# A change to a kernel

A Trainium2 kernel in raw Bass. Each change is traced through the code before it is run; then its result is given, and at the end why.

## The inputs

From the reference program:

~~~python
D_MODEL = 1024
BATCH = 1
SEQ = 256
DEPTH = 2
N_MIXERS = 2
N_HEADS = 16
HEAD_DIM = D_MODEL // N_HEADS
D_ATTN = N_HEADS * HEAD_DIM
DILATED_GROUPS = ((128, 1), (512, 4), (2048, 16))
N_GROUPS = len(DILATED_GROUPS)
BLOCK = 128
D_FF = 7 * D_MODEL // 2
N_EXPERTS = 8
TOP_K = 2
RMS_EPS = 1e-6
kernel_name = 'hybrid_dilated_stickbreaking_moe'
_drawn_inputs = setup_inputs
def setup_inputs(seed: int = 0) -> dict:
    key = jax.random.key(seed)
    ks = jax.random.split(key, 14)
    n_a = (DEPTH + 1) // 2
    n_b = DEPTH // 2
    def w(k, shape, fan_in):
        return jax.random.normal(k, shape, jnp.float32) * (fan_in ** -0.5)
    return {
        'x': jax.random.normal(ks[0], (BATCH, SEQ, D_MODEL), jnp.float32),
        'mix_norm': 1.0 + 0.02 * jax.random.normal(ks[1], (DEPTH, D_MODEL), jnp.float32),
        'ffn_norm': 1.0 + 0.02 * jax.random.normal(ks[2], (DEPTH, D_MODEL), jnp.float32),
        'dil_w_in': w(ks[3], (n_a, D_MODEL, N_GROUPS * 3 * D_ATTN), D_MODEL),
        'dil_w_out': w(ks[4], (n_a, D_ATTN, D_MODEL), D_ATTN),
        'sb_w_qkv': w(ks[5], (n_b, D_MODEL, 3 * D_ATTN), D_MODEL),
        'sb_w_out': w(ks[6], (n_b, D_ATTN, D_MODEL), D_ATTN),
        'ffn_w_gate_up': w(ks[7], (n_a, D_MODEL, 2 * D_FF), D_MODEL),
        'ffn_w_down': w(ks[8], (n_a, D_FF, D_MODEL), D_FF),
        'moe_w_router': w(ks[9], (n_b, D_MODEL, N_EXPERTS), D_MODEL),
        'moe_w_gate_up': w(ks[10], (n_b, N_EXPERTS, D_MODEL, 2 * D_FF), D_MODEL),
        'moe_w_down': w(ks[11], (n_b, N_EXPERTS, D_FF, D_MODEL), D_FF),
        'final_norm': 1.0 + 0.02 * jax.random.normal(ks[12], (D_MODEL,), jnp.float32),
    }
def setup_inputs(seed=0):
    import zlib
    import numpy as np
    out = dict(_drawn_inputs(seed))
    spreads = {}
    factors = {}
    for name, (base, spread) in spreads.items():
        noise = np.random.default_rng([zlib.crc32(name.encode()), seed]).standard_normal(out[name].shape)
        drawn = base * np.exp(spread * noise) if base else spread * noise
        out[name] = __import__('jax').numpy.asarray(drawn.astype(out[name].dtype))
    for name, factor in factors.items():
        out[name] = (out[name] * factor).astype(out[name].dtype)
    return out
~~~

## The kernel

This version passes the check below. Parts that the changes do not touch are left out, as marked.

~~~python
import numpy as np
import concourse.bass as bass
from concourse import mybir
from concourse.alu_op_type import AluOpType as ALU
from contextlib import ExitStack
F32 = mybir.dt.float32
F32R = mybir.dt.float32r
I32 = mybir.dt.int32
ACT = mybir.ActivationFunctionType
AX = mybir.AxisListType
P = 128
T = 256
TT = T // P
D = 1024
KT = D // P
H, DH = 16, 64
G = 3
FF = 3584
NE = 8
QUARTERS, QH = 4, 4
QN = QH * DH
SEEN = 3 * P
EPS = 1e-6
MASKED = 1e30
SK, SN = 4, 512
RAW, SPLIT = 6, 3
GU_CHUNKS = FF // 256
DOWN_GROUPS = FF // (SK * P)
DIL_UNITS = 3 * G
SB_UNITS = 3
OUT_SLABS = 4
FFN_SLABS = 2 * GU_CHUNKS + 2 * DOWN_GROUPS
DENSE_SLABS = QUARTERS * (DIL_UNITS + SB_UNITS) + 2 * OUT_SLABS + FFN_SLABS
def adjacent_tile(k):
    return slice((k // SK) * SK * P + k % SK, (k // SK + 1) * SK * P, SK)
def plain_tile(k):
# ... lines 37 to 39 left out
    def __init__(self, sem, start=0):
        self.sem, self.n, self.turn, self.per = sem, start, None, 0
    def step(self, by=1):
        self.n += by
        return by
# ... lines 45 to 56 left out
class Slabs:
    def __init__(self):
        self.s = 0
    def next(self):
        s, self.s = self.s, self.s + 1
        return s % RAW, s % SPLIT
def trunk(nc, x, mix_norm, ffn_norm, dil_w_in, dil_w_out, sb_w_qkv, sb_w_out, ffn_w_gate_up, ffn_w_down,
          moe_w_router, moe_w_gate_up, moe_w_down, final_norm, out):
    ctx = ExitStack()
    with ctx:
        at = [nc.sbuf_base + (-nc.sbuf_base) % 64]
        def place(name, shape, dt=F32, offset=None):
            size = int(np.prod(shape[1:])) * 4
            if offset is None:
                offset, at[0] = at[0], at[0] + size + (-size) % 64
            return nc.alloc_sbuf_tensor_at(name, shape, dt, offset=offset)
# ... lines 73 to 77 left out
        x_hi = place("x_hi", [P, KT, T], F32R)
        x_lo_at = at[0]
        x_lo = place("x_lo", [P, KT, T], F32R)
# ... lines 81 to 84 left out
        before = place("before", [P, P])
# ... lines 86 to 89 left out
        rstd = place("rstd", [P, TT])
        mean = place("mean", [P, TT])
        guess = place("guess", [P, TT], I32)
        newton = place("newton", [P, TT])
        region = at[0]
        a_qT = place("a_qT", [P, 2, G, 2 * T])
        a_kT = place("a_kT", [P, 2, G, 2 * T])
        a_v = place("a_v", [P, 2, G, TT * QN])
        a_s = place("a_s", [P, 2, G, SEEN])
        a_pT = place("a_pT", [P, 2, SEEN])
# ... lines 100 to 115 left out
        y_hi = place("y_hi", [P, KT, T], F32R)
        y_lo = place("y_lo", [P, KT, T], F32R)
        b_l = place("b_l", [P, 2, 3 * P])
        b_sp = place("b_sp", [P, 2, 3 * P])
        b_z = place("b_z", [P, 2, 3 * P])
# ... lines 121 to 131 left out
        yg = place("yg", [P, D])
        pick = place("pick", [P, TT, P])
# ... lines 134 to 139 stand in the diff
        slot_of = place("slot_of", [P, TT, 2 * NE + 1])
        gate_of = place("gate_of", [P, TT, 2 * NE + 1])
# ... lines 142 to 147 left out
        bank = [ctx.enter_context(nc.psum_tensor(f"bank{b}", [P, 512], F32)) for b in range(8)]
        def sem(name):
            return ctx.enter_context(nc.semaphore(name))
        raw_full = [sem(f"raw_full{i}") for i in range(RAW)]
        s_hi = sem("hi_made")
        s_split = sem("split_made")
        s_free = sem("split_free")
# ... lines 155 to 164 left out
        s_xlo = sem("xlo_made")
        s_qkv = sem("qkv_read")
        s_h = sem("h_made")
        s_scores = sem("scores_made")
        s_scread = sem("scores_read")
# ... lines 170 to 172 left out
        s_pTread = sem("pT_read")
# ... lines 174 to 186 left out
        s_arg = sem("arg_made")
        s_att = sem("att_made")
        s_o = sem("o_made")
# ... lines 190 to 195 stand in the diff
        s_e2 = sem("gate_exp_made")
        s_rank = sem("rank_made")
# ... lines 198 to 234 left out
        def _(sp):
            slabs = Slabs()
            free = Count(s_split)
            def load(src, narrow=False):
                slot, _ = slabs.next()
                free.step()
                sp.wait_ge(s_split, free.now())
                dst = raw[:, slot].rearrange("p k (a n) -> p (k a) n", a=2) if narrow else raw[:, slot]
                sp.dma_start(dst, src).then_inc(raw_full[slot], 16)
# ... lines 244 to 251 stand in the diff
            def load_gate_up(w):
                for j in range(GU_CHUNKS):
# ... lines 254 to 261 left out
            sp.dma_start(h[:, :, :], x[0].rearrange("(t p) d -> p t d", p=P)).then_inc(s_x, 16)
# ... lines 263 to 279 left out
            sp.wait_ge(s_routed, 1)
            turns = sp.value_load(turns_i[0:1, 0:1], min_val=NE, max_val=2 * NE)
            with sp.If(turns > NE):
                with sp.Fori(0, NE) as e:
                    free.enter(e, FFN_SLABS)
                    load_expert(e)
# ... lines 286 to 291 stand in the diff
        @block.gpsimd
        def _(pool):
# ... lines 294 to 361 left out
        def _(act):
            slabs, c = Slabs(), counts_of()
            filled = [Count(s) for s in raw_full]
            done = Count(s_free, SPLIT)
            def hi():
                a, b = slabs.next()
                filled[a].step(16)
                act.wait_ge(raw_full[a], filled[a].now())
                c[s_free].step()
                act.wait_ge(s_free, c[s_free].now())
                nc.scalar.activation(w_hi[:, b], raw[:, a], ACT.Copy).then_inc(s_hi, c[s_hi].step())
            c[s_free].n = 0
            def norm():
                c[s_ssq].step()
                for t in range(TT):
                    ins = nc.scalar.activation(squares[:, t], h[:, t], ACT.Square, accum_out=ssq[:, t:t + 1])
                ins.then_inc(s_ssq, 1)
            def x_hi_parts():
                for b in range(4):
                    c[s_xT].step()
                    act.wait_ge(s_xT, c[s_xT].now())
# ... lines 383 to 401 stand in the diff
                nc.scalar.activation(dst, bank[(done.n - SPLIT - 1) % 2][:, :], ACT.Copy,
                                     scale=scale).then_inc(s_qkv, c[s_qkv].step())
# ... lines 404 to 409 left out
            def keep_transposed(n):
                for g in range(G):
                    m = n * G + g
# ... lines 413 to 419 stand in the diff
                        ahead()
                        g, part = divmod(u, 3)
                        if q >= 2 and u == 0:
                            act.wait_ge(s_pv, (q - 1) * QH * G)
# ... lines 424 to 431 left out
                    elif u // 2 < QH:
                        probabilities(n)
# ... lines 434 to 443 stand in the diff
            x_hi_parts()
            def gate(j):
                done.step(2)
                act.wait_ge(s_free, done.now())
# ... lines 448 to 451 left out
                nc.scalar.activation(f_hi[:, 2 * j:2 * j + 2].rearrange("p a t -> p (a t)"), f_h[:, j % 2],
                                     ACT.Copy).then_inc(s_fhi, 1)
# ... lines 454 to 465 left out
            def log_part(n):
# ... lines 467 to 469 left out
                nc.scalar.activation(b_l[:, n % 2], bank[2 + n % 2][:, 0:SEEN], ACT.Abs).then_inc(s_astep, step.step())
# ... lines 471 to 474 left out
            def head_slot(n):
                if n < H:
                    log_part(n)
                if 0 <= n - 1 < H:
                    m = n - 1
                    act.wait_ge(s_arg, m + 1)
                    if m >= 2:
                        act.wait_ge(s_o, m - 1)
                    nc.scalar.activation(b_att[:, m % 2], b_z[:, m % 2], ACT.Exp).then_inc(s_att, 1)
# ... lines 484 to 490 stand in the diff
                    dst = (b_qT[:, 2 * q:2 * q + 2].rearrange("p b t -> p (b t)"),
                           b_kT[:, 2 * q:2 * q + 2].rearrange("p b t -> p (b t)"), b_v[:, q])[u]
# ... lines 493 to 510 stand in the diff
                for b in range(2):
                    c[s_xg].step()
                    act.wait_ge(s_xg, c[s_xg].now())
                    nc.scalar.activation(
                        g_hi[:, 4 * b:4 * b + 4].rearrange("p k s -> p (k s)"), bank[6 + b][:, :], ACT.Copy).then_inc(s_ghi, c[s_ghi].step())
            tokens_hi()
            with act.Fori(0, turns) as item:
# ... lines 518 to 521 left out
                def silu(j):
                    done.step(2)
                    act.wait_ge(s_free, done.now())
                    act.wait_ge(s_mread, c[s_mread].now(1 if j >= 2 else 0))
                    nc.scalar.activation(m_sg[:, j % 2], bank[j % 2][:, 0:256], ACT.Silu).then_inc(s_msilu, c[s_msilu].step())
                    c[s_mread].step()
                def hidden_hi(j):
                    c[s_mT].step()
                    act.wait_ge(s_mT, c[s_mT].now())
# ... lines 531 to 555 stand in the diff
                for n in range(2):
                    ins = nc.scalar.activation(yg[:, n * SN:(n + 1) * SN], bank[4 + n][:, :], ACT.Copy)
# ... lines 558 to 567 left out
        def _(dve):
            slabs, c = Slabs(), counts_of()
            done = Count(s_free, SPLIT)
            def lo():
                a, b = slabs.next()
                c[s_hi].step()
                dve.wait_ge(s_hi, c[s_hi].now())
                nc.vector.tensor_tensor(w_lo[:, b], raw[:, a], w_hi[:, b].bitcast(F32),
                                                          ALU.subtract).then_inc(s_split, c[s_split].step())
            n_norm = [0]
            steps = Count(s_nstep)
            def inverse_root():
                def link(ins):
                    ins.then_inc(s_nstep, steps.step())
                    dve.wait_ge(s_nstep, steps.now())
                link(nc.vector.tensor_scalar(mean[:, :], ssq[:, :], 1.0 / D, EPS, ALU.mult, ALU.add))
                link(nc.vector.tensor_scalar(guess[:, :], mean[:, :].bitcast(I32), 1, None, ALU.logical_shift_right))
# ... lines 585 to 592 stand in the diff
                n = n_norm[0]
                n_norm[0] += 1
                dve.wait_ge(s_ssq, n + 1)
                inverse_root()
                dve.wait_ge(s_gain[n % 2], 16 * (n // 2 + 1))
                for half in range(2):
                    cols = slice(half * SN, (half + 1) * SN)
                    for t in range(TT):
                        ins = nc.vector.scalar_tensor_tensor(out=hn[:, t, cols], in0=h[:, t, cols],
                                                             scalar=rstd[:, t:t + 1], in1=gains[:, n % 2, cols],
                                                             op0=ALU.mult, op1=ALU.mult)
                    ins.then_inc(s_hn, 1)
            def x_lo_parts():
                for b in range(4):
                    k = slice(2 * b, 2 * b + 2)
                    c[s_xhi].step()
                    dve.wait_ge(s_xhi, c[s_xhi].now())
# ... lines 610 to 634 stand in the diff
                nc.vector.tensor_scalar(m, d_int[:, :], stride - 1, None, ALU.bitwise_and).then_inc(s_dint, 1)
                dve.wait_ge(s_dint, 3 * (g - 1) + 1)
                nc.vector.tensor_scalar(a_s[:, 1, g - 1], m, 0.0, MASKED, ALU.not_equal,
                                        ALU.mult).then_inc(s_dint, 1)
# ... lines 639 to 648 stand in the diff
                    m = n * G + g
                    dve.wait_ge(s_scores, m + 1)
# ... lines 651 to 657 stand in the diff
                    ins = nc.vector.tensor_reduce(nmax[:, n % 2, qt:qt + 1], a_s[:, n % 2, :, cols], AX.XY, ALU.max,
                                                  negate=True)
                ins.then_inc(s_max, 1)
            def finish_head(n):
                dve.wait_ge(s_pv, (n + 1) * G)
                nc.vector.reciprocal(zinv[:, :], zsum[:, n % 2]).then_inc(s_zinv, 1)
                dve.wait_ge(s_zinv, n + 1)
                nc.vector.tensor_tensor(hn[:, :, n * DH:(n + 1) * DH],
                                        bank[7][:, 0:TT * DH].rearrange("p (a d) -> p a d", a=TT),
                                        zinv[:, :].unsqueeze(2).to_broadcast([P, TT, DH]), ALU.mult).then_inc(s_y, 1)
            for q in range(QUARTERS + 1):
                for u in range(DIL_UNITS):
# ... lines 670 to 678 left out
                    elif u // 2 < QH - 1:
                        bias_scores(n + 1)
# ... lines 681 to 693 stand in the diff
                dve.wait_ge(s_silu, j + 1)
                if j >= 2:
                    dve.wait_ge(s_flo, j - 1)
                nc.vector.tensor_tensor(f_h[:, j % 2], f_sg[:, j % 2], bank[4 + 2 * (j % 2) + 1][:, :],
                                        ALU.mult).then_inc(s_gu, 1)
# ... lines 699 to 705 left out
            dve.wait_ge(s_free, done.now())
            for t in range(TT):
                for n in range(2):
                    cols = slice(n * SN, (n + 1) * SN)
                    ins = nc.vector.tensor_tensor(h[:, t, cols], h[:, t, cols], bank[2 * t + n][:, :], ALU.add)
# ... lines 711 to 714 left out
            def head_slot(n):
                if n < H:
                    dve.wait_ge(s_astep, 3 * (n + 1))
                    if n >= 2:
                        dve.wait_ge(s_cum, n - 1)
                    z = bank[2 + n % 2][:, 0:SEEN]
                    nc.vector.scalar_tensor_tensor(out=b_sp[:, n % 2], in0=z, scalar=0.0, in1=b_l[:, n % 2],
                                                   op0=ALU.max, op1=ALU.add).then_inc(s_sp, 1)
                    if n >= 2:
                        dve.wait_ge(s_att, n - 1)
                    nc.vector.tensor_tensor(b_z[:, n % 2], z, hide[:, :], ALU.add).then_inc(s_zread, 1)
                if 0 <= n - 1 < H:
# ... lines 727 to 754 stand in the diff
                ins.then_inc(s_rstep, route.step())
                dve.wait_ge(s_rstep, route.now())
            def over_experts(v):
                return v[:, :].unsqueeze(2).to_broadcast([P, TT, NE])
            def first_of_max(lg, m, cand1, one):
# ... lines 760 to 762 left out
                link(nc.vector.tensor_reduce(small[cand1][:, :], r["cand"][:, :, :], AX.X, ALU.max))
                link(nc.vector.tensor_tensor(r[one][:, :, :], r["rev"][:, :, :], over_experts(small[cand1]),
# ... lines 765 to 771 stand in the diff
            first_of_max("lg2", "m2", "c2", "one2")
            link(nc.vector.tensor_tensor(small["d"][:, :], small["m2"][:, :], small["m1"][:, :], ALU.subtract))
            nc.vector.tensor_tensor(r["took"][:, :, :], r["one1"][:, :, :], r["one2"][:, :, :],
                                    ALU.add).then_inc(s_took, 1)
# ... lines 776 to 780 left out
            link(nc.vector.tensor_tensor(r["tmp"][:, :, :], r["one2"][:, :, :], over_experts(small["w2"]), ALU.mult))
# ... lines 782 to 792 left out
            nc.vector.tensor_scalar(turns_i[:, :], turns_f[:, :], float(NE), None, ALU.add).then_inc(s_routed, 1)
            dve.wait_ge(s_routed, 1)
            turns = dve.value_load(turns_i[0:1, 0:1], min_val=NE, max_val=2 * NE)
# ... lines 796 to 801 left out
            def tokens_lo():
                for b in range(2):
# ... lines 804 to 806 left out
                    nc.vector.tensor_tensor(
                        g_lo[:, k].rearrange("p k s -> p (k s)"), bank[6 + b][:, :],
                        g_hi[:, k].rearrange("p k s -> p (k s)").bitcast(F32), ALU.subtract).then_inc(s_glo, c[s_glo].step())
            def add_expert(t):
                for n in range(2):
                    cols = slice(n * SN, (n + 1) * SN)
                    c[s_scat].step()
                    dve.wait_ge(s_scat, c[s_scat].now())
                    nc.vector.tensor_tensor(h[:, t, cols], h[:, t, cols], bank[6 + n][:, :], ALU.add).then_inc(s_added, c[s_added].step())
# ... lines 816 to 818 left out
            with dve.Fori(0, turns) as item:
                c.enter(ITEM, item)
                def hidden(j):
                    c[s_msilu].step()
                    dve.wait_ge(s_msilu, c[s_msilu].now())
                    dve.wait_ge(s_mT, c[s_mT].now(1 if j >= 2 else 0))
                    nc.vector.tensor_tensor(m_h[:, j % 2], m_sg[:, j % 2], bank[j % 2][:, 256:512],
                                                              ALU.mult).then_inc(s_mread, c[s_mread].step())
                    c[s_mT].step()
                def hidden_lo(j):
                    k = slice(2 * j, 2 * j + 2)
                    c[s_mhi].step()
                    dve.wait_ge(s_mhi, c[s_mhi].now())
                    nc.vector.tensor_tensor(
# ... lines 833 to 849 stand in the diff
                                                          gate_of[:, t, bass.ds(item, 1)], ALU.is_equal, ALU.mult)
# ... lines 851 to 867 stand in the diff
            add_expert(0)
            add_expert(1)
            norm()
        @block.tensor
        def _(pe):
            slabs, c = Slabs(), counts_of()
            split = Count(s_split, RAW)
            def matmul(*a, **k):
                return nc.tensor.matmul(*a, **k)
            def next_slab():
                _, b = slabs.next()
                c[s_split].step()
                pe.wait_ge(s_split, c[s_split].now())
                return b
            def three(dst, left, right, start, stop):
                (lh, ll), (rh, rl) = left, right
                matmul(dst, lh, rh, start=start, stop=False)
                matmul(dst, ll, rh, start=False, stop=False)
                return matmul(dst, lh, rl, start=False, stop=stop)
            def wait_tile(k):
                if k % 2 == 0 and new_x[0]:
                    c[s_xlo].step()
                    pe.wait_ge(s_xlo, c[s_xlo].now())
                    new_x[0] -= 1
            new_x = [0]
            def unit(dst, features):
# ... lines 894 to 896 left out
                for k in range(KT):
                    wait_tile(k)
                    for a in range(2):
                        out_ = dst[:, a * T:(a + 1) * T]
                        cols = slice(a * P, (a + 1) * P)
# ... lines 902 to 904 left out
                        else:
                            (sh, sl), (mh, ml) = (x_hi[:, k, cols], x_lo[:, k, cols]), (hi_[:, k], lo_[:, k])
                        matmul(out_, sh, mh, start=first, stop=False, **two)
# ... lines 908 to 922 stand in the diff
                    for kl in range(SK):
                        k = kh * SK + kl
# ... lines 925 to 933 left out
                    ins.then_inc(s_free, c[s_free].step())
            def transpose_pair(b, dst, cols):
                for kk in range(2):
                    for t in range(TT):
                        ins = nc.tensor.transpose(dst[:, kk * T + t * P:kk * T + (t + 1) * P],
                                                  hn[:, t, cols(2 * b + kk)], ident[:, :])
                ins.then_inc(s_xT, c[s_xT].step())
# ... lines 941 to 947 left out
            nc.tensor.sem_inc(s_free, SPLIT)
            pe.wait_ge(s_const, 2)
            transpose_x(plain_tile)
            tiles = ((slice(0, P), slice(0, P)), (slice(P, T), slice(0, P)), (slice(P, T), slice(P, T)))
            def qk_part(tile, n, g, tok):
# ... lines 953 to 974 stand in the diff
                m, (q, i) = n * G + g, divmod(n, QH)
                pe.wait_ge(s_pTread, m + 1)
                if g == 0 and n >= 1:
                    pe.wait_ge(s_y, n)
                for a, (qt, kt) in enumerate(((0, 0), (1, 0), (1, 1))):
                    v = a_v[:, q % 2, g, kt * QN + i * DH:kt * QN + (i + 1) * DH]
# ... lines 981 to 986 stand in the diff
                        if q * DIL_UNITS + u >= 2:
# ... lines 988 to 990 left out
                    if q == 0:
                        continue
# ... lines 993 to 1027 stand in the diff
                if j >= 2:
                    pe.wait_ge(s_gu, j - 1)
                by_features([bank[4 + 2 * (j % 2) + n] for n in range(2)])
            pe.wait_ge(s_gu, GU_CHUNKS)
            for kg in range(DOWN_GROUPS):
                pe.wait_ge(s_flo, 2 * kg + 2)
                for half in range(2):
                    b = next_slab()
                    for kl in range(SK):
                        k = kg * SK + kl
                        for t in range(TT):
                            tok = slice(t * P, (t + 1) * P)
                            ins = three(bank[2 * t + half][:, :], (f_hi[:, k, tok], f_lo[:, k, tok]),
                                        (w_hi[:, b, kl], w_lo[:, b, kl]), start=k == 0, stop=k == FF // P - 1)
                    ins.then_inc(s_free, c[s_free].step())
# ... lines 1043 to 1046 left out
            def head_slot(n):
                if n < H:
                    if n >= 2:
                        pe.wait_ge(s_zread, n - 1)
                    z = bank[2 + n % 2]
                    matmul(z[:, 0:T], head_part(b_kT, n, slice(0, P)), head_part(b_qT, n, slice(0, T)), start=True,
                           stop=True)
                    matmul(z[:, T:SEEN], head_part(b_kT, n, slice(P, T)), head_part(b_qT, n, slice(P, T)), start=True,
                           stop=True).then_inc(s_z, 1)
# ... lines 1056 to 1074 stand in the diff
                                     stop=kt == 1)
                    ins.then_inc(s_o, 1)
            read = QUARTERS * DIL_UNITS
            for q in range(QUARTERS):
                for u in range(SB_UNITS):
# ... lines 1080 to 1083 left out
                    if m in HEADS_AFTER:
                        pe.wait_ge(s_qkv, read + q * SB_UNITS)
# ... lines 1086 to 1111 stand in the diff
            took = r["took"]
            matmul(bank[5][:, 0:NE], before[:, :], took[:, 0], start=True, stop=True)
# ... lines 1114 to 1116 left out
            matmul(bank[5][:, 2 * NE:3 * NE], ones[:, :], took[:, 1], start=False, stop=True).then_inc(s_rank, 1)
            pe.wait_ge(s_routed, 1)
            turns = pe.value_load(turns_i[0:1, 0:1], min_val=NE, max_val=2 * NE)
# ... lines 1120 to 1211 left out
~~~

## The check

Each version is built for the chip and then run in the instruction-level simulator with its race detector on. The run must end, and the outputs must be finite and agree with the reference within bounds. A version can fail by a data race, a semaphore race, a deadlock, NaN or inf, wrong values, a read of memory that it has not written, or a refusal by the build. The simulator fills memory that was never written with NaN and refuses most reads of bytes that still belong to an earlier tile.

## Change 1, to the kernel above

~~~diff
--- before.py
+++ after.py
@@ -134,6 +134,7 @@
         pick_w = place("pick_w", [P, TT, P])
         put_w = place("put_w", [P, TT * P])
         w_rt = place("w_rt", [P, KT, NE])
+        w_rt2 = place("w_rt2", [P, KT, 2, NE], F32R)
         names = ["lg", "eq", "cand", "one1", "one2", "lg2", "took", "gate", "tmp", "rev", "rank"]
         r = {n: place("r_" + n, [P, TT, NE]) for n in names}
         small = {n: place("r_" + n, [P, TT]) for n in ["m1", "c1", "m2", "c2", "d", "e", "den", "w1", "w2"]}
@@ -190,6 +191,8 @@
         s_ohi = sem("o_hi_made")
         s_olo = sem("o_lo_made")
         s_wrt = sem("router_loaded")
+        s_rthi = sem("router_hi_made")
+        s_rtlo = sem("router_lo_made")
         s_lg = sem("logits_made")
         s_rstep = sem("route_step")
         s_took = sem("took_made")
@@ -244,8 +247,8 @@
             def square(w, kh, cols):
                 return w[kh * SK * P:(kh + 1) * SK * P, cols].rearrange("(k p) n -> p k n", p=P)
             def load_out(w):
-                for ch in range(2):
-                    for kh in range(2):
+                for kh in range(2):
+                    for ch in range(2):
                         load(square(w, kh, slice(ch * SN, (ch + 1) * SN)))
             def load_unit(w, col):
                 load(w[:, col:col + QN].rearrange("(k p) n -> p k n", p=P), True)
@@ -286,6 +289,10 @@
                     free.leave(NE)
             with sp.Else():
                 pass
+            for n in range(2):
+                slot, _ = slabs.next()
+                sp.wait_ge(s_split, turns * FFN_SLABS + DENSE_SLABS + n + 1)
+                sp.sem_inc(raw_full[slot], 16)
             sp.wait_ge(s_hn, 10)
             sp.dma_start(out[0].rearrange("(t p) d -> p t d", p=P), hn[:, :, :]).then_inc(s_out, 16)
             sp.wait_ge(s_out, 16)
@@ -383,19 +390,18 @@
                     nc.scalar.activation(
                         x_hi[:, 2 * b:2 * b + 2].rearrange("p k t -> p (k t)"), bank[b][:, :], ACT.Copy).then_inc(s_xhi, c[s_xhi].step())
             def ahead():
-                if slabs.s < DENSE_SLABS:
-                    hi()
+                hi()
             def y_hi_parts():
                 c[s_xT].step()
                 b = (c[s_xT].n - 1) % 4
                 act.wait_ge(s_xT, c[s_xT].now())
-                nc.scalar.activation(x_hi[:, 2 * b:2 * b + 2].rearrange("p k t -> p (k t)"), bank[(0, 1, 0, 2)[b]][:, :],
+                nc.scalar.activation(x_hi[:, 2 * b:2 * b + 2].rearrange("p k t -> p (k t)"), bank[(4, 6, 4, 2)[b]][:, :],
                                      ACT.Copy).then_inc(s_xhi, c[s_xhi].step())
             act.wait_ge(s_x, 16)
             norm()
             ahead()
+            x_hi_parts()
             ahead()
-            x_hi_parts()
             def keep_unit(dst, scale):
                 done.step()
                 act.wait_ge(s_free, done.now())
@@ -413,7 +419,7 @@
                     act.wait_ge(s_pT, m + 1)
                     if m >= 2:
                         act.wait_ge(s_pv, m - 1)
-                    nc.scalar.activation(a_pT[:, m % 2], bank[5 + m % 2][:, 0:SEEN], ACT.Copy).then_inc(s_pTread, 1)
+                    nc.scalar.activation(a_pT[:, m % 2], bank[5][:, 0:SEEN], ACT.Copy).then_inc(s_pTread, 1)
             for q in range(QUARTERS + 1):
                 for u in range(DIL_UNITS):
                     if q < QUARTERS:
@@ -434,10 +440,11 @@
                     if q == QUARTERS and u in (0, 2):
                         for _ in range(2 if u == 0 else 1):
                             y_hi_parts()
+                    if q == QUARTERS and u in (2, 4):
+                        ahead()
+            y_hi_parts()
             ahead()
-            y_hi_parts()
-            for _ in range(OUT_SLABS - 1):
-                ahead()
+            ahead()
             done.step(OUT_SLABS)
             act.wait_ge(s_h, 2)
             norm()
@@ -484,7 +491,7 @@
                 if n - 2 >= 0 and n % 2 == 1:
                     m = n - 2
                     act.wait_ge(s_o, m + 1)
-                    nc.scalar.activation(y_hi[:, m // 2], bank[6 + m // 2 % 2][:, 0:T], ACT.Copy).then_inc(s_ohi, 1)
+                    nc.scalar.activation(y_hi[:, m // 2], bank[6][:, 0:T], ACT.Copy).then_inc(s_ohi, 1)
             for q in range(QUARTERS):
                 for u in range(SB_UNITS):
                     ahead()
@@ -493,18 +500,21 @@
                     keep_unit(dst, DH ** -0.5 if u == 0 else 1.0)
                     for n in HEADS_AFTER.get(q * SB_UNITS + u, []):
                         head_slot(n)
-            head_slot(12)
+            for n in range(12, H + 2):
+                head_slot(n)
+                if n in (12, 13):
+                    ahead()
             ahead()
-            for n in range(13, H + 2):
-                head_slot(n)
-            for _ in range(OUT_SLABS - 1):
-                ahead()
+            ahead()
             done.step(OUT_SLABS)
             act.wait_ge(s_h, 5)
             norm()
+            act.wait_ge(s_wrt, 16)
+            nc.scalar.activation(w_rt2[:, :, 0], w_rt[:, :, :], ACT.Copy).then_inc(s_rthi, 1)
             x_hi_parts()
             act.wait_ge(s_took, 1)
             nc.scalar.activation(small["e"][:, :], small["d"][:, :], ACT.Exp).then_inc(s_e2, 1)
+            nc.scalar.preload_act_table_set("silu_and_others")
             act.wait_ge(s_routed, 1)
             turns = act.value_load(turns_i[0:1, 0:1], min_val=NE, max_val=2 * NE)
             def tokens_hi():
@@ -531,25 +541,21 @@
                     nc.scalar.activation(m_hi[:, 2 * j:2 * j + 2].rearrange("p a s -> p (a s)"),
                                                          bank[2 + j % 2][:, 0:256], ACT.Copy).then_inc(s_mhi, c[s_mhi].step())
                 for j in range(GU_CHUNKS):
-                    hi()
-                    hi()
+                    ahead()
+                    ahead()
+                    silu(j)
                     if j >= 1:
-                        silu(j - 1)
-                    if j >= 2:
-                        hidden_hi(j - 2)
-                    if j == 6:
+                        hidden_hi(j - 1)
+                    if j == 4:
                         c[s_putT].step()
                         act.wait_ge(s_putT, c[s_putT].now())
                         nc.scalar.activation(put_w[:, :], bank[6][:, 0:T], ACT.Copy).then_inc(s_put, c[s_put].step())
                 for kg in range(DOWN_GROUPS):
-                    hi()
-                    hi()
+                    ahead()
+                    ahead()
                     if kg == 0:
-                        silu(GU_CHUNKS - 1)
-                        hidden_hi(GU_CHUNKS - 2)
-                    if kg == 1:
                         hidden_hi(GU_CHUNKS - 1)
-                    if kg == 4:
+                    if kg == 3:
                         tokens_hi()
                 done.step(2 * DOWN_GROUPS)
                 act.wait_ge(s_free, done.now())
@@ -585,8 +591,11 @@
                 link(nc.vector.tensor_scalar(rstd[:, :].bitcast(I32), guess[:, :], -1.0, float(0x5F3759DF), ALU.mult,
                                              ALU.add))
                 for _ in range(3):
-                    link(nc.vector.tensor_tensor(newton[:, :], rstd[:, :], rstd[:, :], ALU.mult))
-                    link(nc.vector.tensor_tensor(newton[:, :], newton[:, :], mean[:, :], ALU.mult))
+                    for t in range(TT):
+                        ins = nc.vector.scalar_tensor_tensor(
+                            out=newton[:, t:t + 1], in0=rstd[:, t:t + 1], scalar=mean[:, t:t + 1],
+                            in1=rstd[:, t:t + 1], op0=ALU.mult, op1=ALU.mult)
+                    link(ins)
                     link(nc.vector.tensor_scalar(newton[:, :], newton[:, :], -0.5, 1.5, ALU.mult, ALU.add))
                     link(nc.vector.tensor_tensor(rstd[:, :], rstd[:, :], newton[:, :], ALU.mult))
             def norm():
@@ -610,25 +619,29 @@
                     nc.vector.tensor_tensor(x_lo[:, k].rearrange("p k t -> p (k t)"), bank[b][:, :],
                                             x_hi[:, k].rearrange("p k t -> p (k t)").bitcast(F32),
                                             ALU.subtract).then_inc(s_xlo, 1)
-            def add_chunk(ch):
-                done.step(2)
+            def add_chunk(ch, *second):
+                done.step()
                 dve.wait_ge(s_free, done.now())
                 for t in range(TT):
                     cols = slice(ch * SN, (ch + 1) * SN)
-                    ins = nc.vector.tensor_tensor(h[:, t, cols], h[:, t, cols], bank[3 * ch + t][:, :], ALU.add)
+                    ins = nc.vector.tensor_tensor(h[:, t, cols], h[:, t, cols],
+                                                  bank[((0, 1), second)[ch][t]][:, :], ALU.add)
                 ins.then_inc(s_h, 1)
             def ahead():
-                if slabs.s < DENSE_SLABS:
-                    lo()
+                lo()
             def y_lo_parts():
                 c[s_xhi].step()
                 b = (c[s_xhi].n - 1) % 4
                 k = slice(2 * b, 2 * b + 2)
                 dve.wait_ge(s_xhi, c[s_xhi].now())
-                nc.vector.tensor_tensor(x_lo[:, k].rearrange("p k t -> p (k t)"), bank[(0, 1, 0, 2)[b]][:, :],
+                nc.vector.tensor_tensor(x_lo[:, k].rearrange("p k t -> p (k t)"), bank[(4, 6, 4, 2)[b]][:, :],
                                         x_hi[:, k].rearrange("p k t -> p (k t)").bitcast(F32),
                                         ALU.subtract).then_inc(s_xlo, 1)
             nc.vector.sem_inc(s_split, RAW)
+            norm()
+            ahead()
+            x_lo_parts()
+            ahead()
             dve.wait_ge(s_const, 1)
             for g, stride in ((1, 4), (2, 16)):
                 m = a_s[:, 0, g - 1].bitcast(I32)
@@ -639,10 +652,6 @@
                 dve.wait_ge(s_dint, 3 * (g - 1) + 2)
                 nc.vector.tensor_tensor(dist[:, g], a_s[:, 1, g - 1], dist[:, 0],
                                         ALU.add).then_inc(s_dint, 1)
-            norm()
-            ahead()
-            ahead()
-            x_lo_parts()
             dve.wait_ge(s_dmask, 2)
             def bias_scores(n):
                 for g in range(G):
@@ -651,7 +660,7 @@
                     if n >= 2:
                         dve.wait_ge(s_pT, (n - 1) * G)
                     nc.vector.scalar_tensor_tensor(out=a_s[:, n % 2, g], in0=dist[:, g], scalar=negslope[:, n:n + 1],
-                                                   in1=bank[2 + g][:, 0:SEEN], op0=ALU.mult,
+                                                   in1=bank[2 + m % 2][:, 0:SEEN], op0=ALU.mult,
                                                    op1=ALU.add).then_inc(s_scread, 1)
                 dve.wait_ge(s_scread, (n + 1) * G)
                 for qt, cols in enumerate((slice(0, P), slice(P, SEEN))):
@@ -681,13 +690,14 @@
                     if q == QUARTERS and u in (0, 2):
                         for _ in range(2 if u == 0 else 1):
                             y_lo_parts()
+                    if q == QUARTERS and u in (2, 4):
+                        ahead()
+            y_lo_parts()
             ahead()
-            y_lo_parts()
-            for _ in range(OUT_SLABS - 1):
-                ahead()
-            done.step(QUARTERS * DIL_UNITS)
-            for ch in range(2):
-                add_chunk(ch)
+            done.step(QUARTERS * DIL_UNITS + OUT_SLABS - 2)
+            add_chunk(0, 4, 6)
+            ahead()
+            add_chunk(1, 4, 6)
             norm()
             x_lo_parts()
             def gated(j):
@@ -727,28 +737,31 @@
                     m = n - 1
                     dve.wait_ge(s_zread, m + 1)
                     dve.wait_ge(s_cum, m + 1)
-                    nc.vector.tensor_tensor(b_z[:, m % 2], b_z[:, m % 2], bank[4 + m % 2][:, 0:SEEN],
+                    nc.vector.tensor_tensor(b_z[:, m % 2], b_z[:, m % 2], bank[4][:, 0:SEEN],
                                             ALU.subtract).then_inc(s_arg, 1)
                 if n - 2 >= 0 and n % 2 == 1:
                     b = (n - 2) // 2
                     dve.wait_ge(s_ohi, b + 1)
-                    nc.vector.tensor_tensor(y_lo[:, b], bank[6 + b % 2][:, 0:T], y_hi[:, b].bitcast(F32),
+                    nc.vector.tensor_tensor(y_lo[:, b], bank[6][:, 0:T], y_hi[:, b].bitcast(F32),
                                             ALU.subtract).then_inc(s_olo, 1)
             for q in range(QUARTERS):
                 for u in range(SB_UNITS):
                     ahead()
                     for n in HEADS_AFTER.get(q * SB_UNITS + u, []):
                         head_slot(n)
-            head_slot(12)
+            for n in range(12, H + 2):
+                head_slot(n)
+                if n in (12, 13):
+                    ahead()
             ahead()
-            for n in range(13, H + 2):
-                head_slot(n)
-            for _ in range(OUT_SLABS - 1):
-                ahead()
-            done.step(QUARTERS * SB_UNITS)
-            for ch in range(2):
-                add_chunk(ch)
+            done.step(QUARTERS * SB_UNITS + OUT_SLABS - 2)
+            add_chunk(0, 5, 7)
+            ahead()
+            add_chunk(1, 5, 7)
             norm()
+            dve.wait_ge(s_rthi, 1)
+            nc.vector.tensor_tensor(w_rt2[:, :, 1], w_rt[:, :, :], w_rt2[:, :, 0].bitcast(F32),
+                                    ALU.subtract).then_inc(s_rtlo, 1)
             x_lo_parts()
             route = Count(s_rstep)
             def link(ins):
@@ -765,7 +778,9 @@
                                              ALU.is_equal))
             dve.wait_ge(s_clear, 1)
             dve.wait_ge(s_lg, 1)
-            link(nc.vector.tensor_copy(r["lg"][:, :, :].rearrange("p t e -> p (t e)"), bank[4][:, 0:TT * NE]))
+            halves = bank[4][:, 0:2 * TT * NE].rearrange("p (t a e) -> p t a e", t=TT, a=2)
+            link(nc.vector.tensor_copy(r["tmp"][:, :, :], halves[:, :, 1]))
+            link(nc.vector.tensor_tensor(r["lg"][:, :, :], halves[:, :, 0], r["tmp"][:, :, :], ALU.add))
             first_of_max("lg", "m1", "c1", "one1")
             link(nc.vector.scalar_tensor_tensor(out=r["lg2"][:, :, :], in0=r["one1"][:, :, :], scalar=-3e38,
                                                 in1=r["lg"][:, :, :], op0=ALU.mult, op1=ALU.add))
@@ -833,17 +848,16 @@
                         m_lo[:, k].rearrange("p a s -> p (a s)"), bank[2 + j % 2][:, 0:256],
                         m_hi[:, k].rearrange("p a s -> p (a s)").bitcast(F32), ALU.subtract).then_inc(s_mlo, c[s_mlo].step())
                 for j in range(GU_CHUNKS):
-                    lo()
-                    lo()
+                    ahead()
+                    ahead()
+                    hidden(j)
                     if j >= 1:
-                        hidden(j - 1)
-                    if j >= 2:
-                        hidden_lo(j - 2)
+                        hidden_lo(j - 1)
+                    if j == 1:
+                        add_expert(0)
                     if j == 2:
-                        add_expert(0)
+                        add_expert(1)
                     if j == 3:
-                        add_expert(1)
-                    if j == 4:
                         dve.wait_ge(s_putT, c[s_putT].now())
                         for t in range(TT):
                             ins = nc.vector.tensor_scalar(pick_w[:, t], slot_no[:, :], slot_of[:, t, bass.ds(item, 1)],
@@ -851,17 +865,14 @@
                         ins.then_inc(s_pickw, c[s_pickw].step())
                         c[s_putT].step()
                 for kg in range(DOWN_GROUPS):
-                    lo()
-                    lo()
+                    ahead()
+                    ahead()
                     if kg == 0:
-                        hidden(GU_CHUNKS - 1)
-                        hidden_lo(GU_CHUNKS - 2)
+                        hidden_lo(GU_CHUNKS - 1)
                     if kg == 1:
-                        hidden_lo(GU_CHUNKS - 1)
-                    if kg == 2:
                         pick_tokens(item + 1)
                         c[s_xg].step(2)
-                    if kg == 4:
+                    if kg == 3:
                         tokens_lo()
                 c.leave(ITEM, turns, {s_hi, s_split, s_pick, s_xg, s_ghi, s_glo, s_msilu, s_mT, s_mread, s_mhi, s_mlo,
                                       s_scat, s_added, s_putT, s_pickw})
@@ -908,15 +919,21 @@
                         matmul(out_, sl, mh, start=False, stop=False, **two)
                         ins = matmul(out_, sh, ml, start=False, stop=last, **two)
                 ins.then_inc(s_free, c[s_free].step())
-            def out_slab(ch, kh, xh, xl):
-                b = next_slab()
-                for kl in range(SK):
+            held = {}
+            def out_part(ch, kh, part, banks, xh, xl, parts=2):
+                if part == 0:
+                    held[ch] = next_slab()
+                b = held[ch]
+                for kl in range(part * SK // parts, (part + 1) * SK // parts):
                     k = kh * SK + kl
                     for t in range(TT):
                         tok = slice(t * P, (t + 1) * P)
-                        ins = three(bank[3 * ch + t][:, :], (xh[:, k, tok], xl[:, k, tok]),
+                        ins = three(bank[banks[ch][t]][:, :], (xh[:, k, tok], xl[:, k, tok]),
                                     (w_hi[:, b, kl], w_lo[:, b, kl]), start=k == 0, stop=k == KT - 1)
-                ins.then_inc(s_free, c[s_free].step())
+                if part == parts - 1:
+                    ins.then_inc(s_free, c[s_free].step())
+            def out_slab(ch, kh, banks, xh, xl):
+                out_part(ch, kh, 0, banks, xh, xl, parts=1)
             def by_features(banks):
                 for kh in range(2):
                     b = next_slab()
@@ -953,22 +970,23 @@
                 q, i = divmod(n, QH)
                 rows = slice((i % 2) * DH, (i % 2 + 1) * DH)
                 return tile[rows, q % 2, g, (i // 2) * T + tok.start:(i // 2) * T + tok.stop]
-            def scores(n):
-                for g in range(G):
-                    if n >= 1:
-                        pe.wait_ge(s_scread, (n - 1) * G + g + 1)
-                    matmul(bank[2 + g][:, 0:P], qk_part(a_qT, n, g, slice(0, P)), qk_part(a_kT, n, g, slice(0, P)),
-                           start=True, stop=True)
-                    matmul(bank[2 + g][:, P:SEEN], qk_part(a_qT, n, g, slice(P, T)), qk_part(a_kT, n, g, slice(0, T)),
-                           start=True, stop=True).then_inc(s_scores, 1)
+            def scores(n, g):
+                m = n * G + g
+                if m >= 2:
+                    pe.wait_ge(s_scread, m - 1)
+                s_ = bank[2 + m % 2]
+                matmul(s_[:, 0:P], qk_part(a_qT, n, g, slice(0, P)), qk_part(a_kT, n, g, slice(0, P)),
+                       start=True, stop=True)
+                matmul(s_[:, P:SEEN], qk_part(a_qT, n, g, slice(P, T)), qk_part(a_kT, n, g, slice(0, T)),
+                       start=True, stop=True).then_inc(s_scores, 1)
             def transpose_p(n, g):
                 m = n * G + g
                 if g == 0:
                     pe.wait_ge(s_exp, n + 1)
-                if m >= 2:
-                    pe.wait_ge(s_pTread, m - 1)
+                if m >= 1:
+                    pe.wait_ge(s_pTread, m)
                 for a in range(3):
-                    ins = nc.tensor.transpose(bank[5 + m % 2][:, a * P:(a + 1) * P],
+                    ins = nc.tensor.transpose(bank[5][:, a * P:(a + 1) * P],
                                               a_s[:, n % 2, g, a * P:(a + 1) * P], ident[:, :])
                 ins.then_inc(s_pT, 1)
             def weigh_v(n, g):
@@ -981,6 +999,7 @@
                     ins = matmul(bank[7][:, qt * DH:(qt + 1) * DH], a_pT[:, m % 2, a * P:(a + 1) * P], v,
                                  start=g == 0 and a == 0, stop=g == G - 1 and a in (0, 2), skip_group_check=True)
                 ins.then_inc(s_pv, 1)
+            banks = ((0, 1), (4, 6))
             for q in range(QUARTERS + 1):
                 for u in range(DIL_UNITS):
                     if q < QUARTERS:
@@ -993,35 +1012,48 @@
                     n = (q - 1) * QH + u // 2
                     if u == 0:
                         pe.wait_ge(s_qkv, q * DIL_UNITS)
-                        scores(n)
+                        for g in range(G):
+                            scores(n, g)
                         if q == QUARTERS:
                             pe.wait_ge(s_y, 2 * QH)
-                            transpose_pair(0, bank[0], plain_tile)
-                            transpose_pair(1, bank[1], plain_tile)
+                            transpose_pair(0, bank[4], plain_tile)
+                            transpose_pair(1, bank[6], plain_tile)
                     elif u % 2 == 1:
+                        more = u // 2 < QH - 1
                         transpose_p(n, 0)
+                        if more:
+                            scores(n + 1, 0)
                         transpose_p(n, 1)
-                        if u // 2 < QH - 1:
-                            scores(n + 1)
+                        if more:
+                            scores(n + 1, 1)
                         weigh_v(n, 0)
                         transpose_p(n, 2)
+                        if more:
+                            scores(n + 1, 2)
                         weigh_v(n, 1)
                     else:
+                        if q == QUARTERS and u == 8:
+                            out_part(1, 1, 0, banks, x_hi, x_lo)
                         weigh_v(n - 1, 2)
-                        if q == QUARTERS and u == 2:
+                        if q < QUARTERS:
+                            continue
+                        if u == 2:
                             pe.wait_ge(s_y, 3 * QH)
                             pe.wait_ge(s_xlo, 5)
-                            transpose_pair(2, bank[0], plain_tile)
-                        if q == QUARTERS and u == 4:
+                            transpose_pair(2, bank[4], plain_tile)
+                            pe.wait_ge(s_xlo, 6)
+                            out_slab(0, 0, banks, x_hi, x_lo)
+                        if u == 4:
                             pe.wait_ge(s_xlo, 7)
-                            out_slab(0, 0, x_hi, x_lo)
+                            out_slab(1, 0, banks, x_hi, x_lo)
+                        if u == 6:
+                            out_part(0, 1, 0, banks, x_hi, x_lo)
             pe.wait_ge(s_y, H)
             transpose_pair(3, bank[2], plain_tile)
             c[s_xlo].step(4)
             pe.wait_ge(s_xlo, c[s_xlo].now())
-            out_slab(0, 1, x_hi, x_lo)
-            out_slab(1, 0, x_hi, x_lo)
-            out_slab(1, 1, x_hi, x_lo)
+            for ch in range(2):
+                out_part(ch, 1, 1, banks, x_hi, x_lo)
             pe.wait_ge(s_h, 2)
             transpose_x(adjacent_tile)
             for j in range(GU_CHUNKS):
@@ -1056,19 +1088,19 @@
                 if 0 <= n - 1 < H:
                     m = n - 1
                     pe.wait_ge(s_spm, m + 1)
-                    if m >= 2:
-                        pe.wait_ge(s_arg, m - 1)
-                    sums = bank[4 + m % 2]
+                    if m >= 1:
+                        pe.wait_ge(s_arg, m)
+                    sums = bank[4]
                     matmul(sums[:, 0:SEEN], from_on[:, :], b_sp[:, m % 2], start=True, stop=False)
                     matmul(sums[:, P:T], ones[:, :], b_sp[:, m % 2, T:SEEN], start=False, stop=True).then_inc(s_cum, 1)
                 if n - 2 >= 0:
                     m = n - 2
                     pe.wait_ge(s_att, m + 1)
-                    if m >= 4 and m % 2 == 0:
-                        pe.wait_ge(s_olo, m // 2 - 1)
+                    if m >= 2 and m % 2 == 0:
+                        pe.wait_ge(s_olo, m // 2)
                     q, i = divmod(m, QH)
                     rows = slice((m % 2) * DH, (m % 2 + 1) * DH)
-                    o = bank[6 + m // 2 % 2]
+                    o = bank[6]
                     for kt in range(2):
                         v = b_v[:, q, kt * QN + i * DH:kt * QN + (i + 1) * DH]
                         ins = matmul(o[rows, kt * P:T], v, b_att[:, m % 2, kt * T:T + kt * P], start=kt == 0,
@@ -1086,26 +1118,30 @@
                     for n in HEADS_AFTER.get(m, []):
                         head_slot(n)
             pe.wait_ge(s_qkv, read + QUARTERS * SB_UNITS)
-            head_slot(12)
-            pe.wait_ge(s_olo, 4)
-            out_slab(0, 0, y_hi, y_lo)
-            for n in range(13, H + 2):
+            banks = ((0, 1), (5, 7))
+            for n in range(12, H + 2):
                 head_slot(n)
+                if n in (12, 13):
+                    pe.wait_ge(s_olo, 4)
+                    out_slab(n - 12, 0, banks, y_hi, y_lo)
+                if n in (14, 15):
+                    pe.wait_ge(s_olo, 6)
+                    out_part(n - 14, 1, 0, banks, y_hi, y_lo)
             pe.wait_ge(s_olo, H // 2)
-            out_slab(0, 1, y_hi, y_lo)
-            out_slab(1, 0, y_hi, y_lo)
-            out_slab(1, 1, y_hi, y_lo)
+            for ch in range(2):
+                out_part(ch, 1, 1, banks, y_hi, y_lo)
             pe.wait_ge(s_h, 5)
             transpose_x(adjacent_tile)
             new_x[0] = 0
             c[s_xlo].step(4)
             pe.wait_ge(s_xlo, c[s_xlo].now())
-            pe.wait_ge(s_wrt, 16)
+            pe.wait_ge(s_rtlo, 1)
             for t in range(TT):
                 tok = slice(t * P, (t + 1) * P)
                 for k in range(KT):
                     for part, xx in enumerate((x_hi, x_lo)):
-                        ins = matmul(bank[4][:, t * NE:(t + 1) * NE], xx[:, k, tok].bitcast(F32), w_rt[:, k],
+                        ins = matmul(bank[4][:, 2 * t * NE:2 * (t + 1) * NE], xx[:, k, tok],
+                                     w_rt2[:, k].rearrange("p a e -> p (a e)"),
                                      start=k == 0 and part == 0, stop=k == KT - 1 and part == 1)
             ins.then_inc(s_lg, 1)
             pe.wait_ge(s_took, 1)
~~~

### Trace

**Step 1. The hunks.**
- Adds `w_rt2` [P, 8, 2, 8] F32R, 512 bytes a partition, and `s_rthi`, `s_rtlo`.
- `load_out` goes kh outer, ch inner. `sp` adds two dummy fills of `raw_full` at the end.
- ACT: `ahead` loses its guard; y parts read banks 4, 6, 4, 2; startup order; `a_pT` from bank 5; aheads spread; `y_hi` from bank 6; `w_rt2` copy; a table preload; expert loop shifted.
- DVE: fused Newton product, `add_chunk` by one slab, startup `norm` before `dist`, scores from bank 2 + m % 2, sums from bank 4, outputs from bank 6, split logits, expert loop shifted.
- PE: `out_part` with held slabs, `scores(n, g)`, one-bank transposes, one-bank sums and o, router on F32R.

**Step 2. Slab order.** PE consumes (ch0,kh0), (ch1,kh0), then `held[0]`, `held[1]` for kh1. The loader now gives exactly that order in both output projections, so weights and uses match.

**Step 3. Number of `ahead` calls.** ACT: 2 at start, 36 units, 2 at u = 2 and 4, 2 after: 42, against 40 slabs. The dense FFN keeps 42, so 84. Then 12 units, 2 in the slots, 2 after: 100 = 98 + 2. DVE: `ahead` before `add_chunk(0)` and one between the chunks, each time, gives the same 100.
The expert loop adds 42 a turn. Does the surplus of two hang at the end? `sp` waits `turns * FFN_SLABS + DENSE_SLABS + n + 1`. With `s_split` started at 6 this needs only total − 5 and total − 4 splits, then `sp.sem_inc(raw_full[slot], 16)` releases ACT. Slots stay aligned because 42 % 6 = 0 and 42 % 3 = 0. The earlier DMA on that slot was already waited on by ACT, as the split proves, so the increments are ordered.
Slabs 99 and 100 belong to the first expert and are needed before routing. Its loads must lie before `sp.wait_ge(s_routed, 1)`, since only the extra eight follow it; those lines are left out.

**Step 4. Dilated scores on two banks.** m = 0, 1 use banks 2, 3; m = 2 waits `s_scread` ≥ 1, the read of m = 0. In the middle, n = 4: `scores(5, 2)` is m = 17, waiting 16, which is DVE's read of (5, 0); DVE needs `s_pT` ≥ 12, heads 0 to 3, already issued. No cycle. Transposes on bank 5 wait `s_pTread` ≥ m. For (n, 2), ACT waits `s_pv` ≥ 3n+1, and `weigh_v(n, 0)` stands before that transpose. This closes too.

**Step 5. First output projection.** Banks 4 and 6 are no longer used by attention. Pairs 0, 1 go to 4, 6; pair 2 to bank 4 after `s_xlo` 5; `out_slab(0, 0)` after 6 reads k 0–3. `out_slab(1, 0)` overwrites 4 and 6 after `s_xlo` 7, which covers pairs 0 to 2. k 4, 5 follow that wait, k 6, 7 wait for 8.
Splits: slabs 39 and 40 come at u = 2 and 4. `hi` 40 needs slab 37 freed, which PE does at u = 2; PE first needs slab 39 at u = 6. Slabs 41 and 42 overwrite slots freed by 38 and 39, never slab 40's slot. `add_chunk(0)` waits for slab 39: 36 + 2 + 1 = 39. Its reads of banks 0, 1 run beside PE writes in 4, 6, so the bank collision rule in the Trainium skill's PSUM page is respected.

**Step 6. Stick-breaking.** Sums in bank 4: head m waits `s_arg` ≥ m, made in the previous slot. o in bank 6: head 2b+2 waits `s_olo` ≥ b+1, made in slot 2b+3, while PE is in slot 2b+4. The last pair ends in slot 17.
Slabs 95, 96 at n = 12, 13 wait `s_olo` 4, made in slot 9. Parts at 14, 15 use k 4, 5 after `s_olo` 6, made in slot 13. ACT splits 97 at 12 and 98 at 13, the latter needing slab 95, freed by PE at 12. `add_chunk(0)` counts 82 + 14 + 1 = 97. Chunk 1 in banks 5, 7 touches neither 4 nor 6.

**Step 7. Router.** ACT waits `s_wrt`, writes hi; DVE waits `s_rthi`, writes lo; PE waits `s_rtlo`. Who writes each byte before the read is settled. N = 16 columns at 16t; t = 1's start clears bits only, and t = 0 is already complete, so its data stays. `halves` reads (t, a, e) in that layout. The add takes one PSUM tensor and `r["tmp"]`, one PSUM input as the PSUM page allows; the link orders it. Hi plus lo sums x·w, including the low-low term. `w_rt2` is written after `s_h` 5, when attention is over.

**Step 8. Newton and startup.** Each column computes rstd·mean·rstd; the link on the second instruction covers both under DVE's in-order queue. Startup: is something of `dist` under `x_lo`? `x_lo_at` is kept for an overlay whose line is left out. If `d_int` sat there, moving `x_lo_parts` first would ruin it; `squares`, which may be of x_lo's size, is the other candidate. The printed lines do not decide. The semaphore order itself has no cycle: nothing in `norm` needs `dist`.

**Step 9. Expert loop.** Formerly at j ACT had pairs up to j, then `silu(j-1)`, `hidden_hi(j-2)`. Now it has pairs up to j+1, then `silu(j)`, `hidden_hi(j-1)`: the same sequence moved one trip. First trip: pairs 0, 1 split, `silu(0)`. Last: `hidden_hi(13)` at kg = 0, tokens at kg = 3. DVE moves likewise.
The exception is `put`, from j = 6 to 4, one trip earlier in relative terms. DVE's `pick_w` at j = 3 precedes it. If PE's transpose came only after pair 6, ACT would wait before splitting it and hang; PE's loop is left out. At j = 4 pairs through 5 are available.

**Step 10. The preload.** `preload_act_table_set("silu_and_others")` only selects tables; the following Copy is filler in every set, per the ScalarE page. Whether the builder takes the name is not printed.

**Step 11. Weighing.** No printed line yields a fault. The riskiest new access is chunk 1's start in banks 4 and 6 over the y transposes, closed by `pe.wait_ge(s_xlo, 7)`. Among what remains are the hidden PE position of the put transpose (deadlock) and the hidden overlay at `x_lo_at`. The forecast is a pass.

Verdict before the run: it passes the check (chance of passing: 72 in 100).

### Result

The version passed the check.

## Why change 1 passed

A near version failed with a semaphore race:

~~~text
SemaphoreRace: SP (I-1036) increments semaphore 102:raw_full2 from 1152 to 1168 and is not ordered after Activation (I-2385)'s wait for it >= 1152, which can be met by SP (I-634) (incremented it to 1152) and also by this update: on hardware the wait may pass after either.
~~~

From that version to this one:

~~~diff
--- before.py
+++ after.py
@@ -290,6 +290,7 @@
             with sp.Else():
                 pass
-            for _ in range(2):
+            for n in range(2):
                 slot, _ = slabs.next()
+                sp.wait_ge(s_split, turns * FFN_SLABS + DENSE_SLABS + n + 1)
                 sp.sem_inc(raw_full[slot], 16)
             sp.wait_ge(s_hn, 10)
~~~

The easiest place to break is the pair of dummy fills that feed the two surplus splits. `DENSE_SLABS` is 98 and `FFN_SLABS` 42. The message's 1152 is 72 fills of 16, which fits 8 turns: 98 + 8·42 = 434 slabs, indices 2, 8, …, 428 in slot 2. Since 434 % 6 = 2, the dummies go to slots 2 and 3.

The near version ran `sp.sem_inc(raw_full[slot], 16)` with no wait of its own. SP (I-1036) could raise `raw_full2` from 1152 to 1168 while Activation (I-2385) still waited for 1152, so either the last real DMA (SP I-634) or the dummy might meet that wait.

The added `sp.wait_ge(s_split, turns * FFN_SLABS + DENSE_SLABS + n + 1)` asks for 435, then 436. `s_split` starts at 6 by `nc.vector.sem_inc(s_split, RAW)`, so these mean 429 and 430 splits: the last slabs of slots 2 and 3. DVE splits only after `s_hi`, and ACT raises `s_hi` only after its `raw_full` wait, so each contested wait has passed. Both splits use real slabs, so no cycle arises. The rule comes from the message; the order comes from the code.

On a chip. No chip run of this version is shown, and a pass in the simulator leaves that open.

The trace in hindsight. The forecast was right. Step 3 decided it: it recounted `s_split` from 6, found total − 5 and total − 4 splits (429 and 430 of 434), and said the earlier fill "was already waited on by ACT, as the split proves", which is what the near version lacked. The pass settles, for the simulator, the doubts resting on left-out lines: the first expert's loads before `s_routed` (step 3), the overlay at `x_lo_at` (step 8), PE's put transpose (step 9), and the builder's acceptance of the preload name (step 10). Step 11 ranked the bank 4 and 6 overwrite as riskiest; the near run shows that the dummy increments of step 3 were the tight place.

To carry over. When a queue adds a plain increment to a semaphore that DMA fills also raise, check that it is ordered after the consumer's wait for the last real fill or after the increments which that wait counts, and recount any wait that gives this order from its semaphore's starting value.
